# A change to a kernel

A Trainium2 kernel in raw Bass. Each change is traced through the code before it is run; then its result is given, and at the end why.

## The inputs

From the reference program:

~~~python
D_MODEL = 1024
BATCH = 1
SEQ = 512
DEPTH = 1
DEC_BATCH = 8
DEC_SEQ = 8
PAST_LEN = 4096
PAGE_SIZE = 128
MIX_WIDTH = D_MODEL
ML_WIDTH = MIX_WIDTH // 2
ML_HEADS = 4
ML_HD = ML_WIDTH // ML_HEADS
ML_CHUNK = 64
CONV_W = 4
RW_WIDTH = MIX_WIDTH - ML_WIDTH
RW_HD = 64
RW_HEADS = RW_WIDTH // RW_HD
DECAY_LORA = 64
AAA_LORA = 64
GATE_LORA = 128
PEER_HEADS = 8
N_KEYS = 128
N_EXPERTS = N_KEYS * N_KEYS
PEER_QDIM = 256
PEER_TOPK = 16
PEER_BLOCK = 128
NORM_EPS = 1e-6
ML_NORM_EPS = 1e-6
GN_EPS = RW_HD * 1e-5
M_INIT = -1e30
ML_COLS = 4 * ML_WIDTH + 2 * ML_HEADS
RW_COLS = 3 * RW_WIDTH + DECAY_LORA + AAA_LORA + GATE_LORA
IN_COLS = ML_COLS + RW_COLS
kernel_name = 'hymba_mlstm_rwkv7_peer_step'
~~~

The reference program's inputs, by name, type and shape:

~~~text
x_prompt: float32 [1, 512, 1024]
x_sample: float32 [8, 8, 1024]
state_mlstm_C: float32 [1, 8, 4, 128, 128]
state_mlstm_n: float32 [1, 8, 4, 128]
state_mlstm_m: float32 [1, 8, 4]
state_mlstm_conv: float32 [1, 8, 3, 1024]
state_rwkv_S: float32 [1, 8, 8, 64, 64]
state_rwkv_shift: float32 [1, 8, 1792]
norm_mix_g: float32 [1, 1024]
w_in: float32 [1, 1024, 3848]
ml_conv_w: float32 [1, 4, 1024]
ml_conv_b: float32 [1, 1024]
ml_b_i: float32 [1, 4]
ml_b_f: float32 [1, 4]
ml_norm_g: float32 [1, 512]
rw_mu: float32 [1, 1792]
rw_w0: float32 [1, 512]
rw_w2: float32 [1, 64, 512]
rw_a0: float32 [1, 512]
rw_a2: float32 [1, 64, 512]
rw_g2: float32 [1, 128, 512]
rw_k_k: float32 [1, 512]
rw_k_a: float32 [1, 512]
rw_r_k: float32 [1, 8, 64]
rw_gn_g: float32 [1, 512]
rw_gn_b: float32 [1, 512]
w_out: float32 [1, 1024, 1024]
norm_ffn_g: float32 [1, 1024]
peer_w_q: float32 [1, 1024, 2048]
peer_sub_keys: float32 [1, 8, 2, 128, 128]
peer_u: float32 [1, 16384, 1024]
peer_v: float32 [1, 16384, 1024]
norm_final_g: float32 [1024]
~~~

## The kernel

This version passes the check below. Parts that the changes do not touch are left out, as marked.

~~~python
import concourse.bass as bass
from concourse import mybir
from contextlib import ExitStack
import math
D = 1024
SEQ = 512
NB, NS = 8, 8
SAMP = NB * NS
NT = SEQ + SAMP
KD = D // 128
MLH = 4
NE = 128 * 128
PT = SEQ // 128
TILES = [(t * 128, 128) for t in range(PT)] + [(SEQ, SAMP)]
DS = SEQ - 64
FTILES = [(0, 128), (128, 128), (256, 128), (384, 64), (DS, 128)]
MCH = 128
RCH = 64
CW = 4
RT_TILES = 14
EXQ = 3 + SEQ + NB * (NS + 3)
EXR = 1 + SEQ + NB * (NS + 1)
HEADS, TOPK = 8, 16
GE = 4
EG = NE // 128 // GE
GU = 2
UG = NE // 128 // GU
ORDER = [4, 0, 1, 2, 3]
HEAD0 = 12
GROUPS_OF = [0, 16, 16, 13, 4]
TAIL = 3
G0 = [HEAD0 + sum(GROUPS_OF[:t]) for t in range(5)]
GATED_END = G0[4] + GROUPS_OF[4]
assert GATED_END + TAIL == UG
QUADS = [2] * 32 + [4 if j in (2, 6, 12) else 2 for j in range(13)] + [4] * 4
QUAD0 = [sum(QUADS[:j]) for j in range(len(QUADS) + 1)]
assert QUAD0[-1] == DS // 4
HEAD_DOTS, TAIL_DOTS = 8, 5
DOTS = [3 if j % 16 in (8, 14, 15) else 2 for j in range(32)] + [1 if q == 4 else 2 for q in QUADS[32:45]] + [3] * 4
DOT0 = [HEAD_DOTS + sum(DOTS[:j]) for j in range(len(DOTS) + 1)]
assert DOT0[-1] + TAIL_DOTS * TAIL == HEADS * TOPK
SLOTS = HEADS * TOPK
RING = 4
GC = 32
NCH = DS // GC
HN = NT // 2
NEG = -1.0e30
ML_END = 2056
PCOL = {}
_at = 0
for _n, _w in [("g_mix", 8), ("conv_w", 32), ("conv_b", 8), ("ml_g", 4), ("mu", 14), ("w0", 4), ("a0", 4),
               ("k_k", 4), ("k_a", 4), ("r_k", 4), ("gn_g", 4), ("gn_b", 4)]:
    PCOL[_n] = _at
    _at += _w
NPAR = _at
def hybrid_step(nc, xT_d, x_d, par_d, small_d, conv0_d, shift0_d, cn0_d, s0_d, w_in, w2_d, a2_d, g2_d,
# ... lines 57 to 62 left out
    ALU = mybir.AluOpType
    ACT = mybir.ActivationFunctionType
    AX = mybir.AxisListType
    ctx = ExitStack()
    with ctx:
        def sb(name, shape, dt=f32, scope=ctx):
            return scope.enter_context(nc.sbuf_tensor(name, shape, dt))
        def sem(name):
            return ctx.enter_context(nc.semaphore(name))
        bank = [ctx.enter_context(nc.psum_tensor(f"bank{i}", [128, 512], f32)) for i in range(8)]
# ... lines 73 to 153 left out
        NV = [sb("NV0", [128, 2, 64], scope=rwk)]
        X = {n: sb("rw_" + n, [128, NT], scope=rwk) for n in
             ["r", "k", "sw", "av", "cum", "En", "kk", "t", "gv", "d"]}
        tok4 = sb("tok4", [128, PT, 4, 128], scope=rwk)
        PAIR = ["be", "ka", "v", "reff", "y"]
# ... lines 159 to 161 left out
        XP = [even, odd]
        ARP = [sb("rw_AR", [128, 2, NT], scope=rwk)[:, :, :], cn0_flat[:, 0:2 * NT].rearrange("p (a n) -> p a n", a=2)]
# ... lines 164 to 166 left out
        XM = [[sb(f"XM{d}_{i}", [128, 2, 3, 64], scope=rwk) for i in range(2)] for d in range(4)]
        TB = [sb(f"TB{d}", [128, 2, 2, 64], scope=rwk) for d in range(4)]
        NV += [sb(f"NV{d}", [128, 2, 64], scope=rwk) for d in range(1, 4)]
        TS = [sb(f"TS{d}", [128, 2, 2, 64], scope=rwk) for d in range(4)]
# ... lines 171 to 173 left out
        PH = [sb(f"PH{i}", [128, 8, 64], scope=rwk) for i in range(2)]
        GtS = [sb(f"GtS{i}", [128, 8, 64], scope=rwk) for i in range(2)]
        PHS = [sb(f"PHS{i}", [128, 8, 64], scope=rwk) for i in range(2)]
# ... lines 177 to 181 left out
        gain = sb("gain", [128, D], scope=pe_sc)
        gate = sb("gate", [128, 5, HEADS * TOPK], scope=pe_sc)
        st = sb("st", [128, 5, 4], scope=pe_sc)
        xs = sb("xs", [128, D], scope=pe_sc)
        pick = sb("pick", [128, SLOTS], u32, scope=pe_sc)
        sdot = sb("sdot", [128, SLOTS], scope=pe_sc)
        slot1 = ExitStack()
        v_raw1 = sb("v_raw1", [128, GE * D], scope=slot1)
        v_hi1 = sb("v_hi1", [128, GE * D], f32r, scope=slot1)
        slot1.close()
        panels = ExitStack()
        wring = sb("wring", [128, 2, KD, 512], scope=panels)
        panels.close()
        u_raw = sb("u_raw", [128, 2, KD, GU * 128], scope=pe_sc)
        u_lo = sb("u_lo", [128, 2, KD, GU * 128], f32r, scope=pe_sc)
        acc = mixT
        xfT = mixT
# ... lines 199 to 201 left out
        w_out_sc.close()
        u_hi = sb("u_hi", [128, 2, KD, GU * 128], f32r, scope=first)
        xhi = sb("xhi", [128, KD, DS], f32r, scope=first)
        sb("gap0", [128, KD * 64], scope=first)
        sub_sc = ExitStack()
        subT = sb("subT", [128, 16, 128], scope=sub_sc)
        sub_sc.close()
        actb = sb("actb", [128, 2, GU, DS], scope=first)
        sb("gap1", [128, 2 * GU * 64], scope=first)
        early = ExitStack()
        qT = sb("qT", [128, 16, NT], scope=early)
# ... lines 213 to 217 left out
        def xf_rows(t):
            return xf[:, t % 2, :] if t < 4 else xs[:, :]
        gst = sb("gst", [128, 2, 128, GC], scope=first)
        hot_b = sb("hot_b", [128, 8, 128, 2], bf16, scope=first)
        hot_a = sb("hot_a", [128, 2, 2, 3, 128, 2], bf16, scope=first)
# ... lines 223 to 234 left out
        sv = sb("sv", [128, 5, 16, 16], scope=first)
        si = sb("si", [128, 5, 16, 16], u32, scope=first)
        sif = sb("sif", [128, 2, HEADS, 16, 2], bf16, scope=first)
        lane16 = sb("lane16", [128, 16, 2], bf16, scope=first)
        cv = sb("cv", [128, HEADS, 16], scope=first)
        ci = sb("ci", [128, HEADS, 16], u32, scope=first)
        cab = sb("cab", [128, 2, HEADS * 16], u32, scope=first)
        cabf = sb("cabf", [128, 2, HEADS * 16], scope=first)
        cpos = sb("cpos", [128, 2, HEADS * 16], bf16, scope=first)
        isel = sb("isel", [128, 2, HEADS * 16], scope=first)
        mx8 = sb("mx8", [128, 2, HEADS], scope=first)
        first.close()
        rows_u = [sca[:, 1 + r // 2, D * (r % 2):D * (r % 2) + D] for r in range(RING)]
        second = ExitStack()
        v_lo1 = sb("v_lo1", [128, GE * D], f32r, scope=second)
        wts1 = sb("wts1", [128, GE, DS], scope=second)
        gring1 = sb("gring1", [128, NCH, GE, GC], scope=second)
        w_hi1 = sb("w_hi1", [128, GE, DS], f32r, scope=second)
        sb("gap2", [128, 768], scope=second)
        v_lo0 = sb("v_lo0", [128, GE * D], f32r, scope=second)
        w_lo0 = sb("w_lo0", [128, GE, DS], f32r, scope=second)
        w_lo1 = sb("w_lo1", [128, GE, DS], f32r, scope=second)
        sb("gap3", [128, 512], scope=second)
        wts0 = sb("wts0", [128, GE, DS], scope=second)
        gring0 = sb("gring0", [128, NCH, GE, GC], scope=second)
        w_hi0 = sb("w_hi0", [128, GE, DS], f32r, scope=second)
        sb("gap4", [128, 448], scope=second)
        rows_v = sb("rows_v", [128, RING, D], scope=second)
        v_raw0 = sb("v_raw0", [128, GE * D], scope=second)
        v_hi0 = sb("v_hi0", [128, GE * D], f32r, scope=second)
        v_raw, v_hi, v_lo = [v_raw0, v_raw1], [v_hi0, v_hi1], [v_lo0, v_lo1]
        wts, gring, w_hi, w_lo = [wts0, wts1], [gring0, gring1], [w_hi0, w_hi1], [w_lo0, w_lo1]
        x1_late = [v_raw0[:, D * t:D * t + D] for t in range(4)] + [v_raw1[:, 0:D]]
        sq_late = v_raw1[:, D:2 * D]
        accS = xs
        second.close()
        pe_sc.close()
        x1_d = nc.dram_tensor("residual_scratch", [NT, D], f32, kind="Internal").ap()
        act_d = nc.dram_tensor("act_scratch", [EG, 128, GE * DS], f32, kind="Internal").ap()
        gate_d = nc.dram_tensor("gate_scratch", [NCH, 128, 128, GC], f32, kind="Internal").ap()
        def pcol(name, t):
            return par[:, PCOL[name] + t:PCOL[name] + t + 1]
        s_par, s_x, s_w, s_init = sem("par_loaded"), sem("xT_loaded"), [sem("w_loaded0"), sem("w_loaded1")], sem("state_loaded")
# ... lines 278 to 282 left out
        s_v = [sem("v_loaded0"), sem("v_loaded1")]
        s_act = [sem("act_stored0"), sem("act_stored1")]
        s_gst = [sem("gates_stored0"), sem("gates_stored1")]
        s_x1s = sem("residual_stored")
        s_u = [sem("u_loaded0"), sem("u_loaded1")]
        s_grp = [sem("group_loaded0"), sem("group_loaded1")]
        s_row = [sem(f"row_gathered{r}") for r in range(RING)]
        c_dve, c_act, c_pool = sem("vector_step"), sem("scalar_step"), sem("gpsimd_step")
        s_const = sem("constants_ready")
# ... lines 292 to 294 left out
        def S(name):
            if name not in held:
                held[name] = sem(name)
            return held[name]
        block = ctx.enter_context(nc.Block())
        JOBS = [("g", 0, 0, 36, 0)]
# ... lines 301 to 304 left out
        NF = len(JOBS)
        HALVES = [6, 0, 2, 4, 1, 3, 5]
        for i, half in enumerate(HALVES):
            JOBS += [("r", i, 128 * j, 128, 2 * half + j) for j in range(2)]
        NJ = len(JOBS)
        BESIDE = [(1, 1, 1, 1), (1, 1, 1, 1), (1, 1, 1, 1), (0, 0, 1, 1)]
        assert NF + sum(map(sum, BESIDE)) == NJ
        def main_samp(ap):
            return [ap[:, 0:SEQ], ap[:, SEQ:NT]]
        GROUPS = [[0, 1, 2, 3], [4]]
        def blocks(tiles, tp):
            return [(slot, slice(64 * c, 64 * c + 64), slice(TILES[t][0] + 64 * c, TILES[t][0] + 64 * c + 64))
                    for slot, t in enumerate(tiles[2 * tp:2 * tp + 2]) for c in range(TILES[t][1] // 64)]
        def beside(p, prep, post):
            ahead = prep(p + 1) if p < 3 else iter(())
            behind = post(p - 1) if p else iter(())
            def step():
                next(behind, None)
                next(ahead, None)
            def rest():
                for _ in behind:
                    pass
                for _ in ahead:
                    pass
            return step, rest
        @block.sync
        def _(sp):
# ... lines 332 to 346 left out
            def load_half(i):
                c0 = ML_END + 256 * HALVES[i]
                sp.dma_start(whalf[i % 2], w_rows[:, :, c0:c0 + 256]).then_inc(s_wh[i % 2], 16)
# ... lines 350 to 383 left out
            def load_w_q(c):
                sp.dma_start(wring[:, c % 2, :, :], w_q.rearrange("(k p) n -> p k n", p=128)[:, :, 512 * c:512 * c + 512]
                             ).then_inc(s_ring[c % 2], 16)
# ... lines 387 to 396 left out
            for g in range(2):
                sp.dma_start(u_raw[:, g, :, :], pu[g]).then_inc(s_u[g], 16)
            with sp.Fori(0, UG // 2 - 1) as i:
                for q in range(2):
                    sp.wait_ge(S(f"u_lo_ready{q}"), i + 1)
                    sp.sem_inc(S("u_slot_seen"), 1)
                    sp.dma_start(u_raw[:, q, :, :], pu[bass.ds(i * 2 + (2 + q), 1)].squeeze(0)).then_inc(s_u[q], 16)
            pv_g = pv.rearrange("(g e p) d -> g p e d", e=GE, p=128)
            gate_v = gate_d.rearrange("c p (g e) t -> g p c (e t)", e=GE)
            def load_values(q, v_src):
                sp.dma_start(v_raw[q][:, :].rearrange("p (e d) -> p e d", e=GE), v_src).then_inc(s_v[q], 16)
            def load_acts(q, a_src):
                sp.dma_start(wts[q][:, :, :].rearrange("p e n -> p (e n)"), a_src).then_inc(s_grp[q], 16)
            def load_gates(q, g_src):
                sp.dma_start(gring[q][:, :, :, :].rearrange("p c e t -> p c (e t)"), g_src).then_inc(s_grp[q], 16)
            sp.wait_ge(S("routed"), 5)
            sp.wait_ge(S("hk_done"), 4)
            load_values(0, pv_g[0])
            sp.wait_ge(S("gmat_done"), DS // 4)
            for q in range(2):
                sp.wait_ge(s_act[q], 16 * 2)
            load_acts(0, act_d[0])
            for q in range(2):
                sp.wait_ge(s_gst[q], 16 * (NCH // 2 + 1))
            load_gates(0, gate_v[0])
            for q in range(2):
                sp.wait_ge(S(f"u_lo_ready{q}"), UG // 2)
            load_values(1, pv_g[1])
            sp.wait_ge(S("dots_done"), 2 * GU + GU * UG)
            for q in range(2):
                sp.wait_ge(s_act[q], 16 * (UG // 2 + 1))
            load_acts(1, act_d[1])
            load_gates(1, gate_v[1])
            sp.dma_start(gain[:, :], gfin_d.partition_broadcast(128)).then_inc(s_x1, 16)
            with sp.Fori(0, EG // 2 - 1) as i:
                for q in range(2):
                    sp.wait_ge(S("w_lo_ready"), i * 2 + (q + 1))
                    sp.wait_ge(S("v_lo_ready"), i * 2 + (q + 1))
                    sp.sem_inc(S("v_slot_seen"), 1)
                    g = bass.ds(i * 2 + (2 + q), 1)
                    load_acts(q, act_d[g].squeeze(0))
                    load_gates(q, gate_v[g].squeeze(0))
                    load_values(q, pv_g[g].squeeze(0))
            sp.wait_ge(S("v_lo_ready"), EG)
            sp.wait_ge(s_x1s, 16 * 5)
            for t, (t0, n) in enumerate(FTILES):
                sp.dma_start(x1_late[t][0:n, :], x1_d[t0:t0 + n, :]).then_inc(s_x1, 16)
            for t, (t0, n) in enumerate(FTILES):
# ... lines 445 to 448 left out
        def _(pool):
            k = [0]
            def link(ins):
                k[0] += 1
                ins.then_inc(c_pool, 1)
                pool.wait_ge(c_pool, k[0])
            def select(out, pattern, base, mult, fill, op=ALU.is_ge):
                link(pool.affine_select(out=out, in_=out, compare_op=op, fill=fill, base=base,
                                        pattern=pattern, channel_multiplier=mult))
# ... lines 458 to 468 left out
            def block_ones(out, p, n, w):
                link(pool.memset(out, 1.0))
                v = out.rearrange("p (c w) -> p c w", w=w)
                select(v, [[-w, n // w], [0, w]], 0, 1, 0.0)
                select(v, [[w, n // w], [0, w]], w - 1, -1, 0.0)
# ... lines 474 to 516 left out
            link(pool.memset(rst_r[:, :], 1.0))
            link(pool.memset(rst_r[:, 0:SEQ:RCH], 0.0))
            pool.memset(rst_r[:, SEQ:NT:NS], 0.0).then_inc(s_const, 1)
            pool.wait_ge(S("mix_ready"), 8)
            pool.iota(io128[:, :], pattern=[[1, 128]], base=0, channel_multiplier=0,
                      allow_small_or_imprecise_dtypes=True).then_inc(S("iota_ready"), 1)
            pool.wait_ge(S("iota_ready"), 1)
            def gather(s, dst, rows, used):
                if s >= RING:
                    pool.wait_ge(S(used), s - RING + 1)
                pool.indirect_dma_start(dst, None, rows[:, :], bass.IndirectOffsetOnAxis(pick[:, s:s + 1], 0)
                                        ).then_inc(s_row[s % RING], 16)
            pool.wait_ge(S("picked"), 1)
            for s in range(SLOTS):
                gather(s, rows_u[s % RING], pu_rows, "row_used")
            pool.wait_ge(S("row_used"), SLOTS)
            for s in range(SLOTS):
                gather(s, rows_v[:, s % RING, :], pv, "row_added")
        @block.scalar
        def _(act):
            k = [0]
            def link(ins):
                k[0] += 1
                ins.then_inc(c_act, 1)
                act.wait_ge(c_act, k[0])
            raised = {}
            def own(signal):
                raised[signal.name] = raised.get(signal.name, 0) + 1
                act.wait_ge(signal, raised[signal.name])
            act.wait_ge(s_x, 16)
            act.wait_ge(s_const, 1)
            for kt in range(KD):
# ... lines 549 to 580 left out
            def conv_sig(h):
                for i in range(2):
                    act.wait_ge(S("conv_ready"), 2 * h + i + 1)
                    act.activation(sg[:, i, :], pre[:, i, :], ACT.Sigmoid).then_inc(S("conv_sig"), 1)
                    own(S("conv_sig"))
            def lora(count, name, bias, p, b):
                act.wait_ge(S("lora_done"), count)
                act.activation(X[name][:, 0:SEQ], bank[b][:, :], ACT.Sigmoid, bias=pcol(bias, p))
                act.activation(X[name][:, SEQ:NT], bank[b + 1][:, 0:SAMP], ACT.Sigmoid, bias=pcol(bias, p)
                               ).then_inc(S("lora_out"), 1)
                own(S("lora_out"))
            def kk_root(p):
                act.wait_ge(S("kk_clamped"), p + 1)
                act.activation(X["t"][:, :], X["t"][:, :], ACT.Sqrt).then_inc(S("kk_norm"), 1)
                own(S("kk_norm"))
            def decay_exps(p):
                act.wait_ge(S("cum_ready"), p + 1)
                link(act.activation(X["En"][:, :], X["cum"][:, :], ACT.Exp, scale=-1.0))
                act.activation(X["cum"][:, :], X["cum"][:, :], ACT.Exp)
                act.activation(X["sw"][:, :], X["sw"][:, :], ACT.Exp).then_inc(S("decay_ready"), 1)
                own(S("decay_ready"))
# ... lines 602 to 772 left out
            for t, (t0, n) in enumerate(FTILES):
# ... lines 774 to 778 left out
                own(S("xfT_ready"))
            act.activation(xhi[:, :, :], xfT[:, :, 0:DS], ACT.Copy).then_inc(S("xhi_ready"), 1)
            for j in range(16):
                act.wait_ge(S("qproj_done"), j + 1)
# ... lines 783 to 787 left out
            for q in range(2):
                act.sem_inc(s_act[q], 16)
                act.sem_inc(s_gst[q], 16)
            def split_u(g):
                act.wait_ge(s_u[g % 2], 16 * (g // 2 + 1))
                act.wait_ge(S("dots_done"), GU * (g + 1))
                act.activation(u_hi[:, g % 2, :, :], u_raw[:, g % 2, :, :], ACT.Copy).then_inc(S("u_hi_ready"), 1)
            def gelu_tile(g, e):
                q, b = g % 2, 2 * (e % 2)
                if e == 0:
                    act.wait_ge(s_act[q], 16 * (g // 2 + 1))
                act.wait_ge(S("dots_done"), 2 * GU + GU * g + e + 1)
                act.activation(actb[:, q, e, :], bank[b][:, 0:DS], ACT.Gelu).then_inc(S("dot_banks_free"), 1)
            def store_acts(g):
                act.wait_ge(S("dot_banks_free"), GU * (g + 1) + 2)
                q = g % 2
                act.dma_start(act_d[g // 2][:, GU * DS * q:GU * DS * (q + 1)], actb[:, q, :, :].rearrange("p e n -> p (e n)")
                              ).then_inc(s_act[q], 16)
            def shift_exp(pos, t):
                n = FTILES[t][1]
                act.wait_ge(S("shifted"), pos + 1)
                act.activation(gate[0:n, t, :], gate[0:n, t, :], ACT.Exp).then_inc(S("gexp_ready"), 1)
            def copy_quad(quad):
                k, c = quad % 16, quad // 8
                o = 4 * (k % 8)
                if k % 8 == 0:
                    act.wait_ge(s_gst[c % 2], 16 * (c // 2 + 1))
                act.wait_ge(S("gmat_done"), quad + 1)
                act.activation(gst[:, c % 2, :, o:o + 4].rearrange("p a t -> p t a"),
                               bank[5 + k % 2][:, :].rearrange("p (t a) -> p t a", t=4), ACT.Copy
                               ).then_inc(S("gmat_copied"), 1)
                if k % 8 == 7:
                    act.wait_ge(S("gmat_copied"), 2 + quad + 1)
                    act.dma_start(gate_d[c], gst[:, c % 2, :, :]).then_inc(s_gst[c % 2], 16)
            split_u(0)
            for g in range(HEAD0):
                split_u(g + 1)
                for e in range(GU):
                    gelu_tile(g, e)
                store_acts(g)
                if g == 4:
                    shift_exp(0, ORDER[0])
                if g == 8:
                    shift_exp(1, ORDER[1])
            for g in range(HEAD0, GATED_END):
                split_u(g + 1)
                first_q, last_q = QUAD0[g - HEAD0], QUAD0[g - HEAD0 + 1]
                half = (last_q - first_q) // 2
                for e in range(GU):
                    gelu_tile(g, e)
                    for quad in range(first_q + half * e, first_q + half * e + half):
                        copy_quad(quad)
                store_acts(g)
                for pos in range(2, 5):
                    if g == G0[pos - 1] + 8:
                        shift_exp(pos, ORDER[pos])
            def high_values(i, g):
                act.wait_ge(s_v[g % 2], i * 16 + 16 * (g // 2 + 1))
                act.activation(v_hi[g % 2][:, :], v_raw[g % 2][:, :], ACT.Copy).then_inc(S("v_hi_ready"), 1)
            def high_weights(i, g):
                act.wait_ge(S("weights_ready"), i * 2 + (g + 1))
                act.activation(w_hi[g % 2][:, :, :], wts[g % 2][:, :, :], ACT.Copy).then_inc(S("w_hi_ready"), 1)
            for g in range(GATED_END, UG):
                if g + 1 < UG:
                    split_u(g + 1)
                gelu_tile(g, 0)
                if g + 1 == UG:
                    high_values(0, 0)
                    high_weights(0, 0)
                gelu_tile(g, 1)
                store_acts(g)
            act.wait_ge(S("row_used"), SLOTS)
            act.activation(sdot[:, :], sdot[:, :], ACT.Gelu).then_inc(S("sample_acts"), 1)
            act.wait_ge(S("dots_done"), 2 * GU + GU * UG)
            high_values(0, 1)
            high_weights(0, 1)
            with act.Fori(0, EG // 2 - 1) as i:
                for g in range(2, 4):
                    act.wait_ge(S("sum_done"), i * 16 + 8 * (g + 1))
                    high_values(i, g)
                    high_weights(i, g)
            for t, (t0, n) in enumerate(FTILES):
                act.wait_ge(S("x2_ready"), t + 1)
                link(act.activation(sq_late[0:n, :], x1_late[t][0:n, :], ACT.Square, accum_out=st[0:n, t, 2:3]))
                act.activation(st[0:n, t, 3:4], st[0:n, t, 2:3], ACT.Sqrt, bias=eps_t[0:n, 0:1], scale=1.0 / D
                               ).then_inc(S("yrms_ready"), 1)
                own(S("yrms_ready"))
        @block.tensor
        def _(pe):
            mm = pe.matmul
# ... lines 878 to 937 left out
            def updates(h):
                pe.wait_ge(S("d_ready"), h + 1)
                pe.wait_ge(S("wv_ready"), h + 1)
                pe.wait_ge(S("qs_ready"), h + 1)
                for j in range(PT + NB):
                    dst = bank[4 + j // 3][:, 129 * (j % 3):129 * (j % 3) + 129]
                    if j < PT:
                        ins = mm(dst, ktok[:, j, :], wv[:, j, :], start=True, stop=True)
                    else:
                        ins = mm(dst, ktok[0:SAMP, PT, :], wvX[:, j - PT, :], start=True, stop=True)
                ins.then_inc(S("upd_done"), 1)
            def numerators(h):
                pe.wait_ge(S("p_ready"), h + 1)
                pe.wait_ge(S("cn_ready"), h + 1)
                for t, (t0, n) in enumerate(TILES):
                    dst = bank[2 + t // 3][0:n, 129 * (t % 3):129 * (t % 3) + 129]
                    ins = mm(dst, pmat[0:n, t, 0:n], vaug[0:n, t, h, :], start=True, stop=t == 0)
                    if 0 < t < PT:
                        ins = mm(dst, qs[:, t0:t0 + n], cn[:, t - 1, :], start=False, stop=True)
                    if t == PT:
                        for b in range(NB):
                            ins = mm(dst, qsX[:, b, :], cn0[:, b, h, :], start=False, stop=b == NB - 1)
                ins.then_inc(S("num_done"), 1)
            def head_back(h):
                pe.wait_ge(S("hs_ready"), h + 1)
                for t, (t0, n) in enumerate(TILES):
                    dst = bank[6][:, 128 * t:128 * t + 128] if t < PT else bank[7][:, 0:n]
                    ins = pe.transpose(dst, hs_t[0:n, t, :], ident[0:n, 0:n])
                ins.then_inc(S("head_back"), 1)
            def prep(p):
                pc = slice(128 * p, 128 * p + 128)
                def main_and_rest(lhsT, rhs, name, b=4):
                    mm(bank[b][:, :], lhsT, rhs[:, 0:SEQ], start=True, stop=True)
                    mm(bank[b + 1][:, 0:SAMP], lhsT, rhs[:, SEQ:NT], start=True, stop=True).then_inc(S(name), 1)
# ... lines 972 to 1031 left out
                def main_and_rest(lhsT, rhs, name):
                    mm(bank[6][:, :], lhsT, rhs[:, 0:SEQ], start=True, stop=True)
                    mm(bank[7][:, 0:SAMP], lhsT, rhs[:, SEQ:NT], start=True, stop=True).then_inc(S(name), 1)
# ... lines 1035 to 1078 left out
            for p in range(4):
# ... lines 1080 to 1082 left out
                for g, tiles in enumerate(GROUPS):
# ... lines 1084 to 1159 left out
                    R = [XM[d][(nst - 1) % 2] for d in range(nd)]
                    if n == 128:
# ... lines 1162 to 1186 left out
                        R = [XM[d][(nst + 1) % 2] for d in range(nd)]
# ... lines 1188 to 1253 left out
            def out_product(jj, kt):
                half, t = divmod(jj, 5)
                t0, n = FTILES[t]
                return mm(bank[jj % 6][0:n, :], mixT[:, kt, t0:t0 + n], w_o[:, half, kt, :], start=kt == 0, stop=kt == KD - 1)
# ... lines 1258 to 1288 left out
            def scores(j):
                pe.wait_ge(S("qT_ready"), j + 1)
                if j == 0:
                    pe.wait_ge(s_sub, 32)
                if j >= 2:
                    pe.wait_ge(S("scores_read"), j - 1)
                for t, (t0, n) in enumerate(FTILES):
                    ins = mm(bank[4 + 2 * (j % 2) + t // 4][0:n, 128 * (t % 4):128 * (t % 4) + 128], qT[:, j, t0:t0 + n],
                             subT[:, j, :], start=True, stop=True)
                ins.then_inc(S("scores_done"), 1)
# ... lines 1299 to 1312 left out
            def dots(i, step, g, e):
                q, b = g % 2, 2 * (e % 2)
                if e == 0:
                    pe.wait_ge(S(f"u_lo_ready{q}"), i * (step // 2) + (g // 2 + 1))
                pe.wait_ge(S("dot_banks_free"), i * (GU * step) + (GU * g + e + 1))
                es = slice(128 * e, 128 * e + 128)
                for kt in range(KD):
                    hi, lo = u_hi[:, q, kt, es], u_lo[:, q, kt, es]
                    xh, xl = xhi[:, kt, :], xlo[:, kt, :]
                    for m, (lhsT, rhs) in enumerate(((hi, xh), (hi, xl), (lo, xh))):
                        on = dict(start=kt == 0 and m == 0, stop=kt == KD - 1 and m == 2)
                        ins = mm(bank[b][:, 0:DS], lhsT, rhs[:, 0:DS], **on)
                ins.then_inc(S("dots_done"), 1)
            def gate_quad(i, t, k):
                pe.wait_ge(S("hots_ready"), i * 16 + (32 * t + k + 1))
                pe.wait_ge(S("gmat_copied"), i * 16 + (32 * t + k + 1))
                for j in range(4):
                    for part in range(3):
                        ins = mm(bank[5 + k % 2][:, 128 * j:128 * j + 128], hot_b[:, 2 * (k % 4) + j // 2, :, j % 2],
                                 hot_a[:, k % 2, j // 2, part, :, j % 2], start=part == 0, stop=part == 2)
                ins.then_inc(S("gmat_done"), 1)
            pe.sem_inc(S("dots_done"), 2 * GU)
# ... lines 1335 to 1364 left out
            pe.sem_inc(S("sum_done"), 2 * KD)
            pe.wait_ge(S("dot_banks_free"), GU * UG + 2)
            pe.wait_ge(S("gmat_copied"), DS // 4 + 2)
            def sums(i, g, first=False, last=False):
                q = g % 2
# ... lines 1370 to 1394 left out
        def _(dve):
            k = [0]
            def link(ins):
                k[0] += 1
                ins.then_inc(c_dve, 1)
                dve.wait_ge(c_dve, k[0])
            raised = {}
            def own(signal):
                raised[signal.name] = raised.get(signal.name, 0) + 1
                dve.wait_ge(signal, raised[signal.name])
            TT, TS_, STT = dve.tensor_tensor, dve.tensor_scalar, dve.scalar_tensor_tensor
            def seqs(ap, lead):
                return ap[:, lead + SEQ:].rearrange("p (b s) -> p b s", b=NB)
            def steps(ap):
                return ap.rearrange("p (b s) -> p b s", b=NB)
# ... lines 1410 to 1476 left out
            def silu(h):
                dve.wait_ge(S("conv_sig"), 2 * h + 2)
                TT(qh[:, :], pre[:, 0, :], sg[:, 0, :], ALU.mult)
                TT(kh[:, :], pre[:, 1, :], sg[:, 1, :], ALU.mult).then_inc(S("qk_ready"), 1)
                own(S("qk_ready"))
# ... lines 1482 to 1495 left out
            def kk_clamp(p, b):
                dve.wait_ge(S("kk_summed"), p + 1)
                for dst, src in zip(main_samp(X["t"]), (bank[b][:, :], bank[b + 1][:, 0:SAMP])):
                    last = TS_(dst, src, 1e-24, None, ALU.max)
                last.then_inc(S("kk_clamped"), 1)
                own(S("kk_clamped"))
            def decay_sums(p):
                dve.wait_ge(S("lora_out"), 2 * p + 1)
                link(TS_(X["sw"][:, :], X["sw"][:, :], -math.exp(-0.5), None, ALU.mult))
                link(dve.tensor_tensor_scan(X["cum"][:, :], rst_r[:, :], X["sw"][:, :], 0.0, ALU.mult, ALU.add))
            def decay_diff(p):
                TT(X["sw"][:, :], X["cum"][:, :], X["sw"][:, :], ALU.subtract).then_inc(S("cum_ready"), 1)
                own(S("cum_ready"))
            def prep(p):
                P, AR = XP[p % 2], ARP[p % 2]
# ... lines 1511 to 1822 left out
            def top16(val, ind, src, tmp):
                link(dve.max(val[:, 0:8], src))
                link(dve.max_index(ind[:, 0:8], val[:, 0:8], src))
                link(dve.match_replace(tmp, val[:, 0:8], src, -3.0e38))
                link(dve.max(val[:, 8:16], tmp))
                link(dve.max_index(ind[:, 8:16], val[:, 8:16], tmp))
            def split_u(g):
                dve.wait_ge(S("u_hi_ready"), g + 1)
                TT(u_lo[:, g % 2, :, :], u_raw[:, g % 2, :, :], u_hi[:, g % 2, :, :].bitcast(f32), ALU.subtract
                   ).then_inc(S(f"u_lo_ready{g % 2}"), 1)
            def sample_dot(s):
                dve.wait_ge(s_row[s % RING], 16 * (s // RING + 1))
                dve.tensor_tensor_reduce(rows_u[s % RING], rows_u[s % RING], xs[:, :], 1.0, 0.0, ALU.mult, ALU.add,
                                         sdot[:, s:s + 1]).then_inc(S("row_used"), 1)
            def between(pos, j):
                after = ORDER[pos + 1]
# ... lines 1839 to 1853 left out
            def one_hots(pos, t):
# ... lines 1855 to 1866 left out
                for k in range(n // 4):
# ... lines 1868 to 1887 left out
                    if quad + 1 == QUAD0[j + 1]:
                        for r in range(DOT0[j], DOT0[j + 1]):
                            sample_dot(r)
                        if pos < 4:
                            between(pos, j - (G0[pos] - HEAD0))
                        j += 1
                dve.wait_ge(S("hots_ready"), (t0 + n) // 4)
            cand = sca[:, 0, 0:112 * HEADS].rearrange("p (h c) -> p h c", h=HEADS)
            hot = hot16[:, :]
            def candidates(t):
                n = FTILES[t][1]
                link(dve.tensor_copy(sif[0:n, :, :, :, :], si[0:n, t, :, :].rearrange("p (h a) j -> p a h j", a=2).unsqueeze(4)
                                     .to_broadcast([n, 2, HEADS, 16, 2])))
                first_v, second_v = [sv[0:n, t, a:16:2, :] for a in range(2)]
                TT(cand[0:n, :, 0:64].rearrange("p h (a b) -> p h a b", a=4),
                   first_v[:, :, 0:4].unsqueeze(3).to_broadcast([n, HEADS, 4, 16]),
                   second_v.unsqueeze(2).to_broadcast([n, HEADS, 4, 16]), ALU.add)
                link(TT(cand[0:n, :, 64:112].rearrange("p h (a b) -> p h a b", a=12),
                        first_v[:, :, 4:16].unsqueeze(3).to_broadcast([n, HEADS, 12, 4]),
                        second_v[:, :, 0:4].unsqueeze(2).to_broadcast([n, HEADS, 12, 4]), ALU.add))
            def best_pairs(t, h):
                n = FTILES[t][1]
                top16(cv[0:n, h, :], ci[0:n, h, :], cand[0:n, h, :], sc2[0:n, 0:112])
            def gate_heads(t):
                n = FTILES[t][1]
                return n, gate[0:n, t, :].rearrange("p (h k) -> p h k", h=HEADS)
            def shift_gates(pos, t):
                n, gt = gate_heads(t)
                TT(gt, cv[0:n, :, :], cv[0:n, :, 0:1].to_broadcast([n, HEADS, 16]), ALU.subtract).then_inc(S("shifted"), 1)
                own(S("shifted"))
            def positions(t):
# ... lines 1919 to 1930 left out
            def find_places(t):
                n = FTILES[t][1]
                link(TT(hot[0:n, :].rearrange("p (k j r) -> p k j r", k=128, j=16),
                        cpos[0:n, :, :].rearrange("p a (k r) -> p (a k) r", r=2).unsqueeze(2).to_broadcast([n, 128, 16, 2]),
                        lane16[0:n, :, :].unsqueeze(1).to_broadcast([n, 128, 16, 2]), ALU.is_equal))
            def place_keys(t):
                n = FTILES[t][1]
                hot5 = hot[0:n, :].rearrange("p (a h k j) -> p a h k j", a=2, h=HEADS, k=8)
                link(TT(hot5, hot5, sif[0:n, :, :, :, :].rearrange("p a h j r -> p a h (j r)").unsqueeze(3)
                        .to_broadcast([n, 2, HEADS, 8, 32]), ALU.mult))
            def sum_keys(t):
                n = FTILES[t][1]
                link(dve.tensor_reduce(isel[0:n, :, :].rearrange("p a (k r) -> p (a k) r", r=2),
                                       hot[0:n, :].rearrange("p (k j r) -> p k r j", k=128, j=16), AX.X, ALU.add))
            def norm_gates(pos, t):
                n, gt = gate_heads(t)
                dve.wait_ge(S("gexp_ready"), pos + 1)
                link(dve.tensor_reduce(mx8[0:n, 0, :], gt, AX.X, ALU.add))
                link(dve.reciprocal(mx8[0:n, 1, :], mx8[0:n, 0, :]))
                TT(gt, gt, mx8[0:n, 1, :].unsqueeze(2).to_broadcast([n, HEADS, 16]), ALU.mult).then_inc(S("routed"), 1)
                own(S("routed"))
            def key_list(j, t):
                n = FTILES[t][1]
                top16(sv[0:n, t, j, :], si[0:n, t, j, :],
                      bank[4 + 2 * (j % 2) + t // 4][0:n, 128 * (t % 4):128 * (t % 4) + 128], sc2[0:n, 0:128])
# ... lines 1956 to 1961 left out
            dve.wait_ge(S("xhi_ready"), 1)
            TT(xlo[:, :, 0:DS], xfT[:, :, 0:DS], xhi[:, :, :].bitcast(f32), ALU.subtract).then_inc(S("xlo_ready"), 1)
            split_u(0)
            for j in (14, 15):
                dve.wait_ge(S("scores_done"), j + 1)
                for t in range(2):
                    key_list(j, t)
                split_u(j - 13)
                for t in range(2, 5):
                    key_list(j, t)
            dve.wait_ge(s_x1s, 16 * 5)
            split_u(3)
            candidates(4)
            for h in range(5):
                best_pairs(4, h)
            split_u(4)
            for h in range(5, 8):
                best_pairs(4, h)
            shift_gates(0, 4)
            positions(4)
            split_u(5)
            find_places(4)
            place_keys(4)
            split_u(6)
            sum_keys(4)
            norm_gates(0, 4)
# ... lines 1988 to 1991 left out
            for h in range(2):
                best_pairs(0, h)
            split_u(7)
            for h in range(2, 7):
                best_pairs(0, h)
            split_u(8)
            best_pairs(0, 7)
            shift_gates(1, 0)
            positions(0)
            find_places(0)
            split_u(9)
            place_keys(0)
            split_u(10)
            sum_keys(0)
            norm_gates(1, 0)
            for s in range(4):
                sample_dot(s)
            split_u(11)
            for s in range(4, HEAD_DOTS):
                sample_dot(s)
            split_u(12)
            for pos in range(1, 5):
                one_hots(pos, ORDER[pos])
            def sample_add(s):
                dve.wait_ge(s_row[s % RING], 16 * ((SLOTS + s) // RING + 1))
                if s:
                    dve.wait_ge(S("row_added"), s)
                    STT(out=accS[:, :], in0=rows_v[:, s % RING, :], scalar=sdot[:, s:s + 1], in1=accS[:, :], op0=ALU.mult,
                        op1=ALU.add).then_inc(S("row_added"), 1)
                else:
                    TS_(accS[:, :], rows_v[:, 0, :], sdot[:, 0:1], None, ALU.mult).then_inc(S("row_added"), 1)
            def weights(g):
                q = g % 2
                dve.wait_ge(s_grp[q], 32 * (g // 2 + 1))
                for e in range(GE):
                    w = wts[q][:, e, :].rearrange("p (c t) -> p c t", c=NCH)
                    ins = TT(w, w, gring[q][:, :, e, :], ALU.mult)
                ins.then_inc(S("weights_ready"), 1)
            def split_weights(g):
                q = g % 2
                dve.wait_ge(S("w_hi_ready"), g + 1)
                TT(w_lo[q][:, :, :], wts[q][:, :, :], w_hi[q][:, :, :].bitcast(f32), ALU.subtract).then_inc(S("w_lo_ready"), 1)
            def split_v(g):
                q = g % 2
                dve.wait_ge(S("v_hi_ready"), g + 1)
                TT(v_lo[q][:, :], v_raw[q][:, :], v_hi[q][:, :].bitcast(f32), ALU.subtract).then_inc(S("v_lo_ready"), 1)
            for g in range(GATED_END, UG):
                if g + 1 < UG:
                    split_u(g + 1)
                for r in range(TAIL_DOTS):
                    sample_dot(DOT0[-1] + TAIL_DOTS * (g - GATED_END) + r)
            dve.wait_ge(s_gst[0], 16 * (NCH // 2 + 1))
            split_v(0)
            weights(0)
            split_weights(0)
            dve.wait_ge(S("row_used"), SLOTS)
            dve.wait_ge(S("sample_acts"), 1)
            link(TT(sdot[:, :], sdot[:, :], gate[:, 4, :], ALU.mult))
            for g in range(EG):
                if g + 1 < EG:
                    weights(g + 1)
                for r in range(4):
                    if r == 2 and g + 1 < EG:
                        split_v(g + 1)
                        split_weights(g + 1)
                    sample_add(4 * g + r)
            for c in range(KD):
                dve.wait_ge(S("sum_done"), 2 * KD + 8 * (EG - 1) + c + 1)
                dve.tensor_copy(acc[:, c, 0:DS], bank[c][:, 0:DS]).then_inc(S("sum_banks_free"), 1)
            dve.wait_ge(s_x1, 16 * 11)
            for t, (t0, n) in enumerate(FTILES):
                if t < 4:
                    dve.wait_ge(S("back_done"), t + 1)
                else:
                    dve.wait_ge(S("row_added"), SLOTS)
                for half in range(2):
                    cs = slice(512 * half, 512 * half + 512)
# ... lines 2069 to 2077 left out
_OUTS = [("y", (NT, D)), ("cn_p", (128, MLH, 129)), ("m", (4, 1 + NB)), ("conv", (128, 8, 1 + NB, 3)),
         ("s_p", (128, 4, 64)), ("shift", (128, RT_TILES, 1 + NB)), ("cn_s", (128, MLH, NB, 129)),
         ("s_s", (128, 4, NB, 64))]
def kernel(**inputs):
# ... lines 2082 to 2084 left out
    I = {k: np.asarray(v) for k, v in inputs.items()}
# ... lines 2086 to 2096 left out
    sub = I["peer_sub_keys"][0].reshape(16, 128, 128).transpose(2, 0, 1)
    pu = I["peer_u"][0].reshape(UG, GU * 128, KD, 128).transpose(0, 3, 2, 1)
    ins = [("xT", x.T), ("x", x), ("par", par), ("small", small), ("conv0", conv0), ("shift0", shift0), ("cn0", cn0),
           ("s0", s0), ("w_in", I["w_in"][0]), ("w2", I["rw_w2"][0]), ("a2", I["rw_a2"][0]), ("g2", I["rw_g2"][0]),
# ... lines 2101 to 2104 left out
    for name, a in ins:
        a = np.ascontiguousarray(a)
        arrays["in_" + name] = a
        args.append(nc.dram_tensor("in_" + name, a.shape, mybir.dt.from_np(a.dtype), kind="ExternalInput").ap())
    for name, shape in _OUTS:
        args.append(nc.dram_tensor("out_" + name, shape, mybir.dt.float32, kind="ExternalOutput").ap())
# ... lines 2111 to 2126 left out
~~~

## The check

Each version is built for the chip and then run in the instruction-level simulator with its race detector on. The run must end, and the outputs must be finite and agree with the reference within bounds. A version can fail by a data race, a semaphore race, a deadlock, NaN or inf, wrong values, a read of memory that it has not written, or a refusal by the build. The simulator fills memory that was never written with NaN and refuses most reads of bytes that still belong to an earlier tile.

## Change 1, to the kernel above

~~~diff
--- before.py
+++ after.py
@@ -35,10 +35,10 @@
 QUADS = [2] * 32 + [4 if j in (2, 6, 12) else 2 for j in range(13)] + [4] * 4
 QUAD0 = [sum(QUADS[:j]) for j in range(len(QUADS) + 1)]
 assert QUAD0[-1] == DS // 4
-HEAD_DOTS, TAIL_DOTS = 8, 5
-DOTS = [3 if j % 16 in (8, 14, 15) else 2 for j in range(32)] + [1 if q == 4 else 2 for q in QUADS[32:45]] + [3] * 4
+HEAD_DOTS, TAIL_DOTS = 8, [3, 2]
+DOTS = [4 if j % 16 > 11 else 2 for j in range(32)] + [1 if q == 4 else 2 for q in QUADS[32:45]] + [3] * 4
 DOT0 = [HEAD_DOTS + sum(DOTS[:j]) for j in range(len(DOTS) + 1)]
-assert DOT0[-1] + TAIL_DOTS * TAIL == HEADS * TOPK
+assert DOT0[-1] + sum(TAIL_DOTS) == HEADS * TOPK
 SLOTS = HEADS * TOPK
 RING = 4
 GC = 32
@@ -247,19 +247,20 @@
         rows_u = [sca[:, 1 + r // 2, D * (r % 2):D * (r % 2) + D] for r in range(RING)]
         second = ExitStack()
         v_lo1 = sb("v_lo1", [128, GE * D], f32r, scope=second)
-        wts1 = sb("wts1", [128, GE, DS], scope=second)
-        gring1 = sb("gring1", [128, NCH, GE, GC], scope=second)
+        rows_v = sb("rows_v", [128, RING, D], scope=second)
         w_hi1 = sb("w_hi1", [128, GE, DS], f32r, scope=second)
-        sb("gap2", [128, 768], scope=second)
+        sb("gap2", [128, 256], scope=second)
         v_lo0 = sb("v_lo0", [128, GE * D], f32r, scope=second)
         w_lo0 = sb("w_lo0", [128, GE, DS], f32r, scope=second)
-        w_lo1 = sb("w_lo1", [128, GE, DS], f32r, scope=second)
+        wts1 = sb("wts1", [128, GE, DS], scope=second)
         sb("gap3", [128, 512], scope=second)
         wts0 = sb("wts0", [128, GE, DS], scope=second)
         gring0 = sb("gring0", [128, NCH, GE, GC], scope=second)
         w_hi0 = sb("w_hi0", [128, GE, DS], f32r, scope=second)
         sb("gap4", [128, 448], scope=second)
-        rows_v = sb("rows_v", [128, RING, D], scope=second)
+        gring1 = sb("gring1", [128, NCH, GE, GC], scope=second)
+        w_lo1 = sb("w_lo1", [128, GE, DS], f32r, scope=second)
+        sb("gap5", [128, 512], scope=second)
         v_raw0 = sb("v_raw0", [128, GE * D], scope=second)
         v_hi0 = sb("v_hi0", [128, GE * D], f32r, scope=second)
         v_raw, v_hi, v_lo = [v_raw0, v_raw1], [v_hi0, v_hi1], [v_lo0, v_lo1]
@@ -414,19 +415,19 @@
             load_values(0, pv_g[0])
             sp.wait_ge(S("gmat_done"), DS // 4)
             for q in range(2):
-                sp.wait_ge(s_act[q], 16 * 2)
+                sp.wait_ge(s_act[q], 16 * 3)
             load_acts(0, act_d[0])
             for q in range(2):
                 sp.wait_ge(s_gst[q], 16 * (NCH // 2 + 1))
             load_gates(0, gate_v[0])
+            load_acts(1, act_d[1])
+            sp.wait_ge(S("row_used"), SLOTS)
+            load_gates(1, gate_v[1])
             for q in range(2):
                 sp.wait_ge(S(f"u_lo_ready{q}"), UG // 2)
             load_values(1, pv_g[1])
-            sp.wait_ge(S("dots_done"), 2 * GU + GU * UG)
             for q in range(2):
                 sp.wait_ge(s_act[q], 16 * (UG // 2 + 1))
-            load_acts(1, act_d[1])
-            load_gates(1, gate_v[1])
             sp.dma_start(gain[:, :], gfin_d.partition_broadcast(128)).then_inc(s_x1, 16)
             with sp.Fori(0, EG // 2 - 1) as i:
                 for q in range(2):
@@ -529,7 +530,7 @@
             pool.wait_ge(S("picked"), 1)
             for s in range(SLOTS):
                 gather(s, rows_u[s % RING], pu_rows, "row_used")
-            pool.wait_ge(S("row_used"), SLOTS)
+            pool.wait_ge(S("dots_done"), 2 * GU + GU * UG)
             for s in range(SLOTS):
                 gather(s, rows_v[:, s % RING, :], pv, "row_added")
         @block.scalar
@@ -852,14 +853,17 @@
                     split_u(g + 1)
                 gelu_tile(g, 0)
                 if g + 1 == UG:
-                    high_values(0, 0)
                     high_weights(0, 0)
                 gelu_tile(g, 1)
                 store_acts(g)
+                if g + 2 == UG:
+                    high_values(0, 0)
+            act.wait_ge(S("dots_done"), 2 * GU + GU * UG)
+            high_values(0, 1)
             act.wait_ge(S("row_used"), SLOTS)
             act.activation(sdot[:, :], sdot[:, :], ACT.Gelu).then_inc(S("sample_acts"), 1)
-            act.wait_ge(S("dots_done"), 2 * GU + GU * UG)
-            high_values(0, 1)
+            for q in range(2):
+                act.wait_ge(s_act[q], 16 * (UG // 2 + 1))
             high_weights(0, 1)
             with act.Fori(0, EG // 2 - 1) as i:
                 for g in range(2, 4):
@@ -2035,11 +2039,10 @@
                 q = g % 2
                 dve.wait_ge(S("v_hi_ready"), g + 1)
                 TT(v_lo[q][:, :], v_raw[q][:, :], v_hi[q][:, :].bitcast(f32), ALU.subtract).then_inc(S("v_lo_ready"), 1)
-            for g in range(GATED_END, UG):
-                if g + 1 < UG:
-                    split_u(g + 1)
-                for r in range(TAIL_DOTS):
-                    sample_dot(DOT0[-1] + TAIL_DOTS * (g - GATED_END) + r)
+            for j in range(2):
+                split_u(GATED_END + j + 1)
+                for r in range(sum(TAIL_DOTS[:j]), sum(TAIL_DOTS[:j + 1])):
+                    sample_dot(DOT0[-1] + r)
             dve.wait_ge(s_gst[0], 16 * (NCH // 2 + 1))
             split_v(0)
             weights(0)
~~~

### Trace

1. The hunks in order.
   - Constants: `TAIL_DOTS` becomes `[3, 2]`, `DOTS` is redistributed, and the assert is reworded.
   - `second` layout: `rows_v`, `wts1`, `gring1` and `w_lo1` move, and `gap2` and `gap5` change.
   - sync: the `s_act` wait goes from 32 to 48. `load_acts(1)` and `load_gates(1)` move up, the latter behind `row_used`. The `dots_done` wait goes.
   - gpsimd: the wait before the second gather loop changes from `row_used` SLOTS to `dots_done`. It touches `s_row` and `rows_v`.
   - scalar: `high_values(0, 0)` moves to the end of g=62, `high_values(0, 1)` goes ahead of the sample Gelu, and `s_act` waits are added before `high_weights(0, 1)`.
   - vector: the tail loop makes two trips with 3 and 2 dots.

2. Counts. The first 32 entries of `DOTS` hold eight 4s and twenty-four 2s, which is 80. The next 13 are three 1s and ten 2s, which is 23. The last four give 12. So `DOT0[-1]` = 8+80+23+12 = 123, and 123+5 = 128, so the assert holds. The tail gives `split_u(62)`, dots 123 to 125, `split_u(63)`, dots 126 and 127. The old loop's third trip had no `split_u`, so none is lost.

3. Layout, in floats from the start of `second`. `v_lo1` is 0–4096, `rows_v` 4096–8192, `w_hi1` 8192–9984, gap to 10240, `v_lo0` to 14336, `w_lo0` to 16128, `wts1` to 17920, gap to 18432, `wts0` to 20224, `gring0` to 22016, `w_hi0` to 23808, gap to 24256, `gring1` to 26048, `w_lo1` to 27840, gap to 28352. `v_raw0` begins at 28352 as before, since the old `rows_v` also ended at 28352. The total does not grow.

4. What lies under these in `first`: `u_hi` 0–4096, `xhi` 4096–7680, `gap0` to 8192, `actb` 8192–9984. `gst` has 8192 floats. If `early` is closed before it, it occupies 10240–18432, which the gaps suggest, though the closing line is left out. Then slot 0 is `v_lo0` and slot 1 covers `w_lo0` and `wts1`. The place of `sca` is also left out.

5. Does `w_hi1` overwrite `actb` while a store still reads it? The added `act.wait_ge(s_act[q], 16 * (UG // 2 + 1))` waits for 528. Each semaphore gets 16 at the start and 32 stores of 16, which is 528, so every store has landed. Closed.

6. Does the early `load_acts(1, act_d[1])` read unwritten DRAM? `act_d[1]` holds groups 2 and 3. `s_act[0]` reaches 48 after group 2's store, and `s_act[1]` after group 3's. `gelu_tile` waits `s_act[q]` at 16·(g//2+1) before reusing the slot, so one store per semaphore is in flight. `wts1` lies in `gst` slot 1, and both `s_gst` waits at 128 (16 + 7·16) come first on the sync queue. Closed by those waits.

7. `gring1` and `w_lo1` take bytes of the old `rows_v`, which was itself filled only after `row_used` reached 128. The new load waits `S("row_used"), SLOTS`, and `w_lo1` is written by VectorE later in its own program, after further semaphore waits. No new hazard shows in the printed lines.

8. `rows_v` now covers `xhi` and `gap0`. The last readers of `xhi` are the dots. `dots_done` starts with 2·GU = 4 and gains 128, so 132 means every dot product is complete. The data are ordered; this explains the new wait.

9. What did the removed gpsimd wait also order? The second loop calls the same `gather`, which ends in `.then_inc(s_row[s % RING], 16)`. For s = 0..3 there is no `used` wait at all. In the first loop gather s waits for `row_used` ≥ s-3, so gather 127 requires only 124, which covers dots 0 to 123. Does 132 on `dots_done` prove the remaining dots done?

10. The last product, `dots(…, 63, 1)`, needs `u_lo_ready1`, raised by VectorE's `split_u(63)`. In VectorE's order that instruction stands after dot 125 and before dots 126 and 127. Its other wait is `dot_banks_free` ≥ 2·63+1+1 = 128. The scalar waits on `GU * (g + 1) + 2` show an initial credit of 2, so this needs the gelu tiles through group 62 only. `high_weights(0, 0)`, which would follow all sample dots through `weights_ready`, comes after `gelu_tile(63, 0)` and is not required for 132. No path from dots 126 or 127 to the 132nd count appears. PE lines 1335–1364 are left out, and no printed line places a `row_used` wait there.

11. Consequence on `s_row[2]`. Dot 126 waits for 16·(126//4+1) = 512. Gathers 2, 6, …, 122 account for 31·16 = 496. Gather 126 should add the last 16. But rows_v gather 2 may be issued once `dots_done` is 132, with gather 126 still in flight, and it adds to the same semaphore. The wait for 512 can then be met by a mixture of both DMAs' increments. `s_row[3]` has the same fault with gather 127 and rows_v gather 3, with dot 127 waiting for 512.

12. Does one queue close this? Both gathers are issued by gpsimd, but the Trainium skill's DMA page says DMAs through one engine are not ordered in completion and that two DMAs in flight sharing a semaphore can satisfy a wait before the first has fully landed. It asks for one semaphore per in-flight slot. So issue order does not close it. Before the change, `row_used` ≥ 128 implied that all 128 waits had been passed and closed exactly this.

13. For `s_row[0]` and `s_row[1]`, dots 124 and 125 precede `split_u(63)`, so 132 does imply them. The fault is limited to slots 2 and 3.

14. Scalar order and deadlock. `high_values(0, 0)` at g=62 needs `s_v[0]`, loaded long before. `high_weights(0, 0)` needs VectorE's `weights(0)`, which needs `split_v(0)` (`v_hi_ready` 1) and `s_grp[0]` 32, neither dependent on later scalar work. `high_values(0, 1)` needs `load_values(1)`, behind `row_used` and `u_lo_ready` on sync; VectorE reaches both without later scalar work. The sample Gelu then raises `sample_acts`, after which `weights(1)` runs and `high_weights(0, 1)` follows. No cycle.

15. `high_values(0, 1)` writes `v_hi1`, which lies on `u_lo`, and still follows `dots_done` 132. `v_lo1` on `u_hi` follows `v_hi_ready` 2 and so the same wait. Ordered.

16. Weighing. Space, counts, DRAM order and the moved buffers hold in the printed lines. The one fault is that second-pass gathers 2 and 3 increment `s_row[2]` and `s_row[3]` without being ordered against dots 126 and 127's waits. If those increments do mix, stale rows and wrong values could follow, but a detector that judges by ordering should report the semaphores first, whatever the timing. The forecast is a semaphore race; the unseen PE lines leave some doubt.

Verdict before the run: it fails with a semaphore race (chance of passing: 20 in 100).

### Result

The version failed with a semaphore race.

~~~text
SemaphoreRace: Pool (I-966) increments semaphore 127:row_gathered2 from 512 to 528 and is not ordered after DVE (I-15580)'s wait for it >= 512, which can be met by Pool (I-952) (incremented it to 512) and also by this update: on hardware the wait may pass after either.
~~~

## Trying a fix

Step 11 found this fault, for the reason in step 10. Pool I-966 is the second-pass gather 2, taking row_gathered2 from 512 to 528; I-952 is gather 126, and DVE I-15580 is dot 126's wait. The pass needs the removed `row_used` wait beside `dots_done`, which also covers slot 3.

~~~diff
--- before.py
+++ after.py
@@ -531,4 +531,5 @@
             for s in range(SLOTS):
                 gather(s, rows_u[s % RING], pu_rows, "row_used")
+            pool.wait_ge(S("row_used"), SLOTS)
             pool.wait_ge(S("dots_done"), 2 * GU + GU * UG)
             for s in range(SLOTS):
~~~

All 128 sample dots raise `row_used`, each after its own wait on `s_row`, so every second-pass increment now follows every first-pass wait. The kept `dots_done` wait still protects `xhi` under `rows_v`. VectorE reaches dot 127 without any second-pass gather, so no cycle arises, and no count or space changes. The remaining risk is a second fault hidden by the first, such as the earlier `high_values(0, 0)` over a buffer whose declaration is left out. Chance of passing: 88 in 100.

The patched version passed the check.

The run confirms that the restored wait removes the reported race and that no second fault or deadlock shows in the simulator; the patched version was not run on a chip. The patch cures the fault. It gives up any overlap of second-pass gathers with dots 126 and 127, and keeps the rest of the change. Separate semaphores for the second pass would be another place to mend.

## Why change 1 failed

A DMA's increment that a wait for at least a count on other DMAs' increments did not count is safe only when it is ordered after that wait, or after the increments that the wait counted. This rule decides the case; the `dots_done` wait gives neither order. Before the change, the 128th count of `row_used` gave the first of them.

A chip would be exposed too: by the page that step 12 cites, a dot could read a stale row. No chip run shows it.

The trace in hindsight. The forecast was right, by the real cause. Steps 9 to 12 decided it. Step 4 rested on a guess about `early` and `gst`, and step 10 on PE lines left out. The result settles the doubt of step 10 for slot 2: nothing there orders dot 126's wait. The patched version clears the layout and early-load questions of steps 3 to 8 for the simulator only. No message names the slot 3 fault of step 11; the restored `row_used` wait covers dot 127 as well.

To carry over. When a wait between two gather loops that share completion semaphores is replaced, check that the new wait still implies, for every consumer's wait on those semaphores, that the wait has passed or that the increments it counts have arrived. This includes consumers that stand in their engine's program behind the instruction on which the new wait rests, as dots 126 and 127 stand behind `split_u(63)`.
